# Scratch-tile tags of the router's first-maximum helper in `route_pick`

A Trainium2 kernel in Tile, reviewed for correctness before it was run.

## The reference

~~~python
import math
import jax, jax.numpy as jnp
from jax import lax
import numpy as np
D_MODEL = 1024
BATCH = 1
SEQ = 1024
DEPTH = 1
HEAD_DIM = D_MODEL // 16
GLA_HEADS = 4
GLA_DK = HEAD_DIM // 2
GLA_DV = HEAD_DIM
GLA_GATE_RANK = 16
GLA_GATE_TAU = 16.0
GLA_CHUNK = 64
CONV_CH = 4 * HEAD_DIM
CONV_GROUPS = 4
CONV_WIDTH = 31
DIFF_HEADS = 4
DIFF_D = HEAD_DIM
Q_BLOCK = 128
D_MIX = GLA_HEADS * GLA_DV + CONV_CH + DIFF_HEADS * 2 * DIFF_D
IN_SPLITS = (GLA_HEADS * GLA_DK, GLA_HEADS * GLA_DK, GLA_HEADS * GLA_DV, GLA_GATE_RANK,
             GLA_HEADS * GLA_DV, 2 * CONV_CH, DIFF_HEADS * 2 * DIFF_D,
             DIFF_HEADS * 2 * DIFF_D, DIFF_HEADS * 2 * DIFF_D)
N_IN = sum(IN_SPLITS)
N_GROUPS = 4
EXPERTS_PER_GROUP = 4
N_EXPERTS = N_GROUPS * EXPERTS_PER_GROUP
TOP_K = 2
D_EXPERT = D_MODEL // 4
EPS = 1e-6
kernel_name = 'hymba_style_hybrid_gla_conv_diffattn_hmoe'
def rms_norm(x, g):
    xf = x.astype(jnp.float32)
    y = xf * lax.rsqrt(jnp.mean(xf * xf, axis=-1, keepdims=True) + EPS)
    return (y * g.astype(jnp.float32)).astype(x.dtype)
def gla_mixer(q, k, v, gate_lr, out_gate, w_gate, b_gate, norm_g):
    B, S, _ = q.shape
    dt = q.dtype
    f32 = jnp.float32
    H, DK, DV, C = GLA_HEADS, GLA_DK, GLA_DV, GLA_CHUNK
    nc = S // C
    log_a = jax.nn.log_sigmoid((gate_lr @ w_gate + b_gate).astype(f32)) / GLA_GATE_TAU
    def to_chunks(t, d):
        return t.astype(f32).reshape(B, nc, C, H, d).transpose(1, 0, 3, 2, 4)
    qc = to_chunks(q, DK) * (DK ** -0.5)
    kc = to_chunks(k, DK)
    vc = to_chunks(v, DV)
    gc = to_chunks(log_a, DK)
    causal = jnp.tril(jnp.ones((C, C), dtype=bool))
    def step(state, inp):
        qi, ki, vi, gi = inp
        b = jnp.cumsum(gi, axis=2)
        o_inter = jnp.einsum('bhik,bhkv->bhiv', qi * jnp.exp(b), state)
        diff = b[:, :, :, None, :] - b[:, :, None, :, :]
        decay = jnp.exp(jnp.where(causal[:, :, None], diff, -jnp.inf))
        scores = jnp.einsum('bhik,bhjk,bhijk->bhij', qi, ki, decay)
        o = o_inter + jnp.einsum('bhij,bhjv->bhiv', scores, vi)
        b_last = b[:, :, -1:, :]
        new_state = (jnp.exp(b_last[:, :, 0, :])[..., None] * state
                     + jnp.einsum('bhjk,bhjv->bhkv', ki * jnp.exp(b_last - b), vi))
        return new_state, o
    s0 = jnp.zeros((B, H, DK, DV), f32)
    _, o = lax.scan(step, s0, (qc, kc, vc, gc))
    o = o.transpose(1, 0, 3, 2, 4).reshape(B, S, H, DV)
    o = rms_norm(o, norm_g).reshape(B, S, H * DV)
    o = o * jax.nn.silu(out_gate.astype(f32))
    return o.astype(dt)
def conv_mixer(u, w, b, gn_g, gn_b):
    dt = u.dtype
    a, gt = jnp.split(u, 2, axis=-1)
    z = a * jax.nn.sigmoid(gt)
    zp = jnp.pad(z, ((0, 0), (CONV_WIDTH - 1, 0), (0, 0)))
    y = lax.conv_general_dilated(zp, w[:, None, :].astype(dt), (1,), 'VALID',
                                 dimension_numbers=('NWC', 'WIO', 'NWC'),
                                 feature_group_count=CONV_CH) + b
    B, S, _ = y.shape
    yf = y.astype(jnp.float32).reshape(B, S, CONV_GROUPS, CONV_CH // CONV_GROUPS)
    mu = jnp.mean(yf, axis=-1, keepdims=True)
    var = jnp.mean(jnp.square(yf - mu), axis=-1, keepdims=True)
    yn = ((yf - mu) * lax.rsqrt(var + EPS)).reshape(B, S, CONV_CH)
    yn = yn * gn_g.astype(jnp.float32) + gn_b.astype(jnp.float32)
    return jax.nn.silu(yn).astype(dt)
def diff_attention(q, k, v, qn_g, kn_g, lq1, lk1, lq2, lk2, subln_g, lambda_init):
    B, S, _ = q.shape
    H, D = DIFF_HEADS, DIFF_D
    f32 = jnp.float32
    qh = rms_norm(q.reshape(B, S, H, 2, D), qn_g).transpose(0, 2, 3, 1, 4)
    kh = rms_norm(k.reshape(B, S, H, 2, D), kn_g).transpose(0, 2, 3, 1, 4)
    vh = v.reshape(B, S, H, 2 * D).transpose(0, 2, 1, 3)
    lam = (jnp.exp(jnp.sum(lq1.astype(f32) * lk1.astype(f32)))
           - jnp.exp(jnp.sum(lq2.astype(f32) * lk2.astype(f32))) + lambda_init)
    scale = D ** -0.5
    k_pos = jnp.arange(S)
    def block(i):
        start = i * Q_BLOCK
        qb = lax.dynamic_slice_in_dim(qh, start, Q_BLOCK, axis=3)
        s = jnp.einsum('bhmqd,bhmkd->bhmqk', qb, kh).astype(f32) * scale
        q_pos = start + jnp.arange(Q_BLOCK)
        s = jnp.where(k_pos[None, :] <= q_pos[:, None], s, -jnp.inf)
        p = jax.nn.softmax(s, axis=-1)
        a = p[:, :, 0] - lam * p[:, :, 1]
        return jnp.einsum('bhqk,bhkv->bhqv', a.astype(vh.dtype), vh)
    o = lax.map(block, jnp.arange(S // Q_BLOCK))
    o = o.transpose(1, 0, 3, 2, 4).reshape(B, S, H, 2 * D)
    o = rms_norm(o, subln_g) * (1.0 - lambda_init)
    return o.reshape(B, S, H * 2 * D)
def hier_moe(h, wg, bg, we, be, w_gate, w_up, w_down):
    B, S, D = h.shape
    f32 = jnp.float32
    t = h.reshape(-1, D)
    T = t.shape[0]
    glog = (t @ wg + bg).astype(f32)
    gprob = jax.nn.softmax(glog, axis=-1)
    g_onehot = jax.nn.one_hot(jnp.argmax(glog, axis=-1), N_GROUPS, dtype=f32)
    p_group = jnp.sum(gprob * g_onehot, axis=-1, keepdims=True)
    elog = (t @ we + be).astype(f32).reshape(T, N_GROUPS, EXPERTS_PER_GROUP)
    elog_sel = jnp.einsum('tge,tg->te', elog, g_onehot)
    eprob = jax.nn.softmax(elog_sel, axis=-1)
    top_p, top_i = lax.top_k(eprob, TOP_K)
    top_p = top_p / jnp.sum(top_p, axis=-1, keepdims=True)
    w_local = jnp.sum(jax.nn.one_hot(top_i, EXPERTS_PER_GROUP, dtype=f32) * top_p[..., None], axis=1)
    gates = (g_onehot[:, :, None] * w_local[:, None, :]).reshape(T, N_EXPERTS) * p_group
    gates = gates.astype(t.dtype)
    y = jnp.zeros_like(t)
    for e in range(N_EXPERTS):
        hid = jax.nn.silu(t @ w_gate[e]) * (t @ w_up[e])
        y = y + gates[:, e:e + 1] * (hid @ w_down[e])
    return y.reshape(B, S, D)
def setup_inputs(seed: int = 0) -> dict:
    key = jax.random.key(seed)
    ks = jax.random.split(key, 32)
    L, D, f32 = DEPTH, D_MODEL, jnp.float32
    def nrm(k, shape, scale):
        return jax.random.normal(k, shape, f32) * scale
    def gain(k, shape):
        return 1.0 + 0.02 * jax.random.normal(k, shape, f32)
    return {
        'x': nrm(ks[0], (BATCH, SEQ, D), 1.0),
        'mix_norm_g': gain(ks[1], (L, D)),
        'w_in': nrm(ks[2], (L, D, N_IN), D ** -0.5),
        'gla_gate_w': nrm(ks[3], (L, GLA_GATE_RANK, GLA_HEADS * GLA_DK), GLA_GATE_RANK ** -0.5),
        'gla_gate_b': nrm(ks[4], (L, GLA_HEADS * GLA_DK), 0.1),
        'gla_norm_g': gain(ks[5], (L, GLA_DV)),
        'conv_w': nrm(ks[6], (L, CONV_WIDTH, CONV_CH), CONV_WIDTH ** -0.5),
        'conv_b': nrm(ks[7], (L, CONV_CH), 0.02),
        'conv_norm_g': gain(ks[8], (L, CONV_CH)),
        'conv_norm_b': nrm(ks[9], (L, CONV_CH), 0.02),
        'diff_qnorm_g': gain(ks[10], (L, DIFF_D)),
        'diff_knorm_g': gain(ks[11], (L, DIFF_D)),
        'diff_lq1': nrm(ks[12], (L, DIFF_D), 0.1),
        'diff_lk1': nrm(ks[13], (L, DIFF_D), 0.1),
        'diff_lq2': nrm(ks[14], (L, DIFF_D), 0.1),
        'diff_lk2': nrm(ks[15], (L, DIFF_D), 0.1),
        'diff_subln_g': gain(ks[16], (L, 2 * DIFF_D)),
        'w_out': nrm(ks[17], (L, D_MIX, D), D_MIX ** -0.5),
        'ffn_norm_g': gain(ks[18], (L, D)),
        'router_group_w': nrm(ks[19], (L, D, N_GROUPS), D ** -0.5),
        'router_group_b': nrm(ks[20], (L, N_GROUPS), 0.01),
        'router_expert_w': nrm(ks[21], (L, D, N_EXPERTS), D ** -0.5),
        'router_expert_b': nrm(ks[22], (L, N_EXPERTS), 0.01),
        'expert_w_gate': nrm(ks[23], (L, N_EXPERTS, D, D_EXPERT), D ** -0.5),
        'expert_w_up': nrm(ks[24], (L, N_EXPERTS, D, D_EXPERT), D ** -0.5),
        'expert_w_down': nrm(ks[25], (L, N_EXPERTS, D_EXPERT, D), D_EXPERT ** -0.5),
    }
def reference(x, mix_norm_g, w_in, gla_gate_w, gla_gate_b, gla_norm_g, conv_w, conv_b,
              conv_norm_g, conv_norm_b, diff_qnorm_g, diff_knorm_g, diff_lq1, diff_lk1,
              diff_lq2, diff_lk2, diff_subln_g, w_out, ffn_norm_g, router_group_w,
              router_group_b, router_expert_w, router_expert_b, expert_w_gate, expert_w_up,
              expert_w_down):
    offsets = [int(o) for o in np.cumsum(IN_SPLITS)[:-1]]
    for l in range(DEPTH):
        hn = rms_norm(x, mix_norm_g[l])
        proj = hn @ w_in[l]
        gq, gk, gv, glr, gog, cu, dq, dk, dv = jnp.split(proj, offsets, axis=-1)
        o_gla = gla_mixer(gq, gk, gv, glr, gog, gla_gate_w[l], gla_gate_b[l], gla_norm_g[l])
        o_conv = conv_mixer(cu, conv_w[l], conv_b[l], conv_norm_g[l], conv_norm_b[l])
        lambda_init = 0.8 - 0.6 * math.exp(-0.3 * l)
        o_diff = diff_attention(dq, dk, dv, diff_qnorm_g[l], diff_knorm_g[l], diff_lq1[l],
                                diff_lk1[l], diff_lq2[l], diff_lk2[l], diff_subln_g[l], lambda_init)
        mix = jnp.concatenate([o_gla, o_conv, o_diff], axis=-1)
        x = x + mix @ w_out[l]
        x = x + hier_moe(rms_norm(x, ffn_norm_g[l]), router_group_w[l], router_group_b[l],
                         router_expert_w[l], router_expert_b[l], expert_w_gate[l],
                         expert_w_up[l], expert_w_down[l])
    return x
_drawn_inputs = setup_inputs
def setup_inputs(seed=0):
    import zlib
    import numpy as np
    out = dict(_drawn_inputs(seed))
    spreads = {}
    factors = {'gla_norm_g': 21.328,
     'conv_norm_g': 19.207,
     'conv_norm_b': 20.334,
     'diff_qnorm_g': 2.893,
     'diff_knorm_g': 3.466,
     'diff_lq2': 21.727,
     'diff_subln_g': 12.736,
     'router_group_b': 28.717,
     'router_expert_b': 27.687,
     'ffn_norm_g': 5.191}
    for name, (base, spread) in spreads.items():
        noise = np.random.default_rng([zlib.crc32(name.encode()), seed]).standard_normal(out[name].shape)
        drawn = base * np.exp(spread * noise) if base else spread * noise
        out[name] = __import__('jax').numpy.asarray(drawn.astype(out[name].dtype))
    for name, factor in factors.items():
        out[name] = (out[name] * factor).astype(out[name].dtype)
    return out
~~~

## The kernel before

This version deadlocked:

~~~text
DeadlockException: Deadlock detected!
Tile mx_6621 (needed by I-6623, InstActivation from kernel.py::77) is waiting for a slot of tag 'mx' (without tag= or offset=, a tile's tag is its name) of pool 'outp' (bufs=4); all of that tag's slots are held by mx_6367, mx_6368, mx_6452, mx_6453.
Tile o_6412 (needed by I-6413, InstTensorScalarPtr from kernel.py::761) is waiting for a slot of tag 'o' (without tag= or offset=, a tile's tag is its name) of pool 'rt' (bufs=2); all of that tag's slots are held by o_6379, o_6402.
Tile mraw_7760 (needed by I-7761, InstDMACopy from kernel.py::924) is waiting for a slot of tag 'mraw' (without tag= or offset=, a tile's tag is its name) of pool 'mrawA' (bufs=2); all of that tag's slots are held by mraw_6448, mraw_6450.
Tile mw0_7609 (needed by I-7611, InstActivation from kernel.py::77) is waiting for a slot of tag 'mw0' (without tag= or offset=, a tile's tag is its name) of pool 'mwA' (bufs=2); all of that tag's slots are held by mw0_6436, mw0_6442.
If the tiles on a line above must be live at the same time, raise bufs= for their tag or give some of them another tag.
  line 1202, in kernel: with _tile.TileContext(nc, schedule_with_timeline_sim=True) as tc:
~~~

Parts that the change does not touch are left out, as marked.

~~~python
import math
from contextlib import ExitStack
import concourse.bass as bass
import concourse.tile as tile
from concourse import mybir
from concourse._compat import with_exitstack
from concourse.masks import make_identity
FT = mybir.dt.float32
FR = mybir.dt.float32r
BF = mybir.dt.bfloat16
I32 = mybir.dt.int32
AF = mybir.ActivationFunctionType
OP = mybir.AluOpType
AX = mybir.AxisListType
S = 1024
D = 1024
NT = 8
KT = 8
EPS = 1e-6
NE = 16
NOV = 15
OV_ALWAYS = 8
GLA_FILL = 10
PAGE2 = 3
LATER = 300
RAW_B = 6
FILLS = ((10, 8, 6, 6), (12, 10, 10, 10), (18, 12, 12, 12), (24, 14, 14, 14))
OFF_Q, OFF_K, OFF_V, OFF_LR, OFF_OG = 0, 128, 256, 512, 528
OFF_CA, OFF_CG, OFF_DQ, OFF_DK, OFF_DV = 784, 1040, 1296, 1808, 2320
R_CG, R_CB, R_CBIAS, R_CW, R_QG, R_KG, R_SUB, R_GLA, R_FG, R_END = 0, 2, 4, 6, 68, 69, 70, 71, 72, 80
# ... lines 31 to 54 left out
def rstd_small(K, pool, ss, n, name, out=None):
    nc = K.nc
    shape = list(ss.shape)
    y = pool.tile(shape, FT, name=name + "y", tag="rs_y")
    nc.scalar.activation(y, ss, AF.Ln, scale=1.0 / n, bias=K.eps)
    nc.scalar.activation(y, y, AF.Exp, scale=-0.5)
    v = pool.tile(shape, FT, name=name + "v", tag="rs_v")
    nc.vector.tensor_scalar(v, ss, 1.0 / n, EPS, op0=OP.mult, op1=OP.add)
    a = pool.tile(shape, FT, name=name + "a", tag="rs_a")
# ... lines 64 to 67 left out
    return out
def sigmoid(K, out, src):
    nc = K.nc
    nc.scalar.activation(out, src, AF.Abs)
    nc.scalar.activation(out, out, AF.Exp, scale=-1.0)
    nc.scalar.activation(out, out, AF.Ln, bias=1.0)
    nc.vector.scalar_tensor_tensor(out, src, 0.0, out, op0=OP.min, op1=OP.subtract)
    nc.scalar.activation(out, out, AF.Exp)
def split(K, hi, lo, src, eng=None):
    K.nc.scalar.activation(hi, src, AF.Copy)
    (eng or K.nc.vector).tensor_tensor(lo, src, hi.bitcast(FT), op=OP.subtract)
def passes(hs, hm):
    return ((hs[0], hm[0]), (hs[0], hm[1]), (hs[1], hm[0]))
def setup(K):
    nc, c = K.nc, K.consts
    I = K.inp
    rows = K.gp.tile([R_END, 128], FT, name="prow")
# ... lines 85 to 95 left out
    pt = K.psum.tile([128, 4, 128], FT, name="ptp", tag="tr")
    nc.tensor.transpose(pt[:, 0, :R_END], rows, K.ident[:R_END, :R_END])
    K.par = c.tile([128, R_END], FT, name="par")
    nc.vector.tensor_copy(K.par, pt[:, 0, :R_END])
    K.qg = c.tile([128, 1], FT, name="qg")
    nc.vector.tensor_scalar(K.qg, K.par[:, R_QG:R_QG + 1], 0.125, None, op0=OP.mult)
    K.subg = c.tile([128, 1], FT, name="subg")
    nc.vector.tensor_scalar(K.subg, K.par[:, R_SUB:R_SUB + 1], 0.8, None, op0=OP.mult)
    K.identb = c.tile([128, 128], BF, name="identb")
    nc.vector.tensor_copy(K.identb, K.ident)
    K.maskb = c.tile([128, 128], BF, name="maskb")
# ... lines 107 to 109 left out
    K.u16 = c.tile([128, 128], FT, name="u16")
# ... lines 111 to 113 left out
    lam = K.gp.tile([128, 4, 64], FT, name="lam")
    for i, nm in enumerate(("diff_lq1", "diff_lk1", "diff_lq2", "diff_lk2")):
        nc.scalar.dma_start(lam[:, i, :], bcast(I[nm].rearrange("o d -> (o d)"), 128))
    lp = K.gp.tile([128, 2, 64], FT, name="lamp")
    lv = lam.rearrange("p (a b) d -> p a b d", b=2)
    nc.vector.tensor_tensor(lp, lv[:, :, 0, :], lv[:, :, 1, :], op=OP.mult)
    ls = K.gp.tile([128, 2], FT, name="lams")
    nc.vector.tensor_reduce(ls, lp, axis=AX.X, op=OP.add)
    le = K.gp.tile([128, 2], FT, name="lame")
    nc.scalar.activation(le, ls, AF.Exp)
    K.nlam = c.tile([128, 1], FT, name="nlam")
    ld = K.gp.tile([128, 1], FT, name="lamd")
# ... lines 126 to 130 left out
def norm_start(K):
    nc = K.nc
    K.ident = K.consts.tile([128, 128], FT, name="ident")
    nc.scalar.preload_act_table_set("natural_log_exp_and_others")
    make_identity(nc, K.ident)
    K.eps = K.consts.tile([128, 1], FT, name="eps")
# ... lines 137 to 139 left out
    K.gmix = K.rowp.tile([128, D], FT, name="gmix", tag="grow")
    nc.scalar.dma_start(K.gmix, bcast(K.inp["mix_norm_g"].rearrange("o d -> (o d)"), 128))
    K.hn = []
    for p in range(4):
        K.hn.append((K.big.tile([128, KT, 256], FR, name=f"hnh{p}", tag="big"),
                     K.big.tile([128, KT, 256], FR, name=f"hnl{p}", tag="big")))
def norm_tile(K, i):
    nc = K.nc
    x = K.x[i]
    j = K.gp.tile([128, D], FT, name="xsq", tag="g1k", bufs=2)
    ss = K.small.tile([128, 1], FT, name="ss")
# ... lines 151 to 155 left out
    for q in range(2):
        pt = K.psum.tile([128, 4, 128], FT, name="pt", tag="tr")
# ... lines 158 to 160 left out
def load_w(K, cols, eng=None):
# ... lines 162 to 165 left out
    for q in range(4):
        raw = K.wraw.tile([128, 2, 384], FT, name="wraw")
# ... lines 168 to 171 left out
        hi = K.wsp.tile([128, 2, 384], FR, name="wh")
        lo = K.wsp.tile([128, 2, 384], FR, name="wl")
# ... lines 174 to 194 left out
def gla_proj(K, gp):
# ... lines 196 to 198 left out
    wh = gp.tile([128, 16, 128], FR, name="w2h", tag="ST").rearrange("p (k a) b -> p k (a b)", k=8)
    W2 = []
    for q in range(4):
        raw = K.wraw.tile([128, 2, 384], FT, name="wraw")
        nc.sync.dma_start(raw[:, :, :256], K.inp["w_in"][0].rearrange("(k p) c -> p k c", p=128)[:, 2 * q:2 * q + 2,
                                                                                         OFF_OG:OFF_CA])
        if q % 2 == 0:
            wl = gp.tile([128, 4, 256], FR, name="w2l", tag="qx", bufs=2)
# ... lines 207 to 213 left out
    K.gog = gp.tile([128, NT, 256], FT, name="gog")
    K.lr = lr = gp.tile([128, NT, 16], FT, name="lr")
    norm_tile(K, 0)
    norm_tile(K, 1)
    for i in range(NT):
        ps = K.psum.tile([128, 512], FT, name="psA", tag="acc", bufs=2)
# ... lines 220 to 224 left out
        ps = K.psum.tile([128, 512], FT, name="psA", tag="acc", bufs=2)
        run(proj_tok(K, W2, 256, i, ps))
        og = gp.tile([128, 256], FT, name="ogr", bufs=2)
        nc.vector.tensor_copy(og, ps[:, :256])
        th = gp.tile([128, 256], FT, name="ogt", bufs=2)
# ... lines 230 to 235 left out
    K.gw = gw = gp.tile([17, 128], FT, name="gw")
# ... lines 237 to 240 left out
    for p in range(4):
        ps = K.psum.tile([128, 512], FT, name="psA", tag="acc", bufs=2)
        yield from proj_ch(K, W3, 0, p, ps[:, :256])
        nc.scalar.activation(K.gq[:, p * 256:(p + 1) * 256], ps[:, :256], AF.Copy, scale=32.0 ** -0.5)
        ps = K.psum.tile([128, 512], FT, name="psA", tag="acc", bufs=2)
        yield from proj_ch(K, W3, 128, p, ps[:, :256])
        nc.scalar.activation(K.gk[:, p * 256:(p + 1) * 256], ps[:, :256], AF.Copy)
def gla_gates(K, gp, F):
    nc = K.nc
    lr, gw = K.lr, K.gw
    for q in range(2):
        pt = K.psum.tile([128, 4, 128], FT, name="pt", tag="tr")
# ... lines 253 to 256 left out
    for q in range(2):
        pz = K.psum.tile([128, 4, 128], FT, name="pz", tag="tr")
# ... lines 259 to 261 left out
        e = gp.tile([128, 4, 128], FT, name="sp", tag="g512", bufs=3)
# ... lines 263 to 268 left out
    for q in range(2):
        pb = K.psum.tile([128, 512], FT, name="pb", tag="tr")
# ... lines 271 to 275 left out
def gla_masks(K, gp):
    nc = K.nc
    K.glm = {}
    for s in (64, 32, 16, 8, 4, 2, 1):
        nb = 64 // s
        f = gp.tile([128, nb, s], FT, name="lmf", tag="lmf", bufs=2)
# ... lines 282 to 286 left out
        m = gp.tile([128, nb, s], I32, name=f"lm{s}")
        nc.vector.tensor_copy(m, f)
        K.glm[s] = m
    K.hind = gp.tile([128, 4], FT, name="hind")
# ... lines 291 to 296 left out
    for b in range(2):
        t = gp.tile([128, 4, 4, 64], FT, name="qx", tag="qx", bufs=2)
        nc.gpsimd.memset(t, 0.0)
        K.qx.append(t)
def gla_half(K, gp, hf, st, F):
# ... lines 302 to 304 left out
    qk = gp.tile([128, 512], FT, name="qk", tag="g512", bufs=3)
    nc.vector.tensor_tensor(qk, q, k, op=OP.mult)
    pd = K.psum.tile([128, 512], FT, name="pd", tag="tr")
# ... lines 308 to 310 left out
    dg = gp.tile([128, 16], FT, name="dg", bufs=2)
    nc.vector.tensor_copy(dg, pd[:, :16])
    ST = gp.tile([128, 16, 128], FT, name="ST")
    nc.vector.tensor_tensor(ST, K.ident.unsqueeze(1).to_broadcast([128, 16, 128]),
                            dg.unsqueeze(2).to_broadcast([128, 16, 128]), op=OP.mult)
    for li, s in enumerate((64, 32, 16, 8, 4, 2, 1)):
        n4 = 4 * 64 // s
        bv = b.rearrange("p (n t s) -> p n t s", t=2, s=s)
        dd = gp.tile([128, 512], FT, name="dd", tag="g512", bufs=3)
# ... lines 320 to 324 left out
        kl = gp.tile([128, 512], FT, name="kl", bufs=2)
# ... lines 326 to 333 left out
        pl = K.psum.tile([128, 1024], FT, name="pl", tag="sc")
# ... lines 335 to 341 left out
    eb = gp.tile([128, 512], FT, name="eb", tag="g512", bufs=3)
    nc.scalar.activation(eb, b, AF.Exp)
    qb = gp.tile([128, 512], FT, name="qb")
    nc.vector.tensor_tensor(qb, q, eb, op=OP.mult)
    db = gp.tile([128, 512], FT, name="db", tag="g512", bufs=3)
# ... lines 347 to 351 left out
    pk = K.psum.tile([128, 4, 128], FT, name="pk", tag="tr")
# ... lines 353 to 355 left out
    kh = gp.tile([128, 4, 128], FT, name="kh")
    nc.scalar.activation(kh, pk, AF.Copy)
    dec = gp.tile([128, 4], FT, name="dec", bufs=2)
    nc.scalar.activation(dec, b3[:, :, 127], AF.Exp)
    pu = K.psum.tile([128, 1024], FT, name="pu", tag="sc")
# ... lines 361 to 363 left out
    um = gp.tile([128, 4, 4, 64], FT, name="um", tag="g1k", bufs=2)
# ... lines 365 to 367 left out
    for c in range(4):
# ... lines 369 to 371 left out
        else:
            ns = gp.tile([128, 256], FT, name="state", bufs=4)
            nc.vector.scalar_tensor_tensor(ns, states[-1], dec[:, c:c + 1], u, op0=OP.mult, op1=OP.add)
            states.append(ns)
    last = gp.tile([128, 256], FT, name="stlast")
    nc.vector.tensor_copy(last, states[-1])
    F.fill(20 * 256)
    po = K.psum.tile([128, 16, 64], FT, name="po", tag="sc")
    pof = po.rearrange("p a d -> p (a d)")
    for c in range(4):
        first = c % 2 == 0
        if states[c] is not None:
            nc.tensor.matmul(pof[:, c * 256:(c + 1) * 256], qb[:, c * 128:(c + 1) * 128], states[c], start=first,
                             stop=False)
            first = False
        for h in range(4):
            nc.tensor.matmul(po[:, c * 4 + h, :], ST[:, c * 4 + h, :], K.gvt[hf * 4 + c][:, h * 64:(h + 1) * 64],
                             start=first, stop=(c % 2 == 1 and h == 3))
            first = False
    on = gp.tile([128, 16, 64], FT, name="on", tag="g1k", bufs=2)
    nc.scalar.activation(on, po, AF.Square)
    ss = gp.tile([128, 16], FT, name="oss", bufs=2)
    nc.vector.tensor_reduce(ss, on, axis=AX.X, op=OP.add)
    r = rstd_small(K, gp, ss, 64, "go")
    nc.vector.tensor_tensor(on, po, r.unsqueeze(2).to_broadcast([128, 16, 64]), op=OP.mult)
    onf = on.rearrange("p a d -> p (a d)")
    nc.gpsimd.tensor_tensor(onf, onf, K.gog[:, hf * 4:hf * 4 + 4, :].rearrange("p a d -> p (a d)"), op=OP.mult)
    F.fill(48 * 256 if hf == 0 else 72 * 256)
    for m in range(2):
        pt = K.psum.tile([128, 4, 128], FT, name="pt", tag="tr")
# ... lines 402 to 406 left out
def conv_proj(K, cp):
    nc = K.nc
    K.z = K.mix[:, 6:8, :]
    for ct in range(2):
        W = load_w(K, [(OFF_CG + ct * 128, OFF_CG + ct * 128 + 128), (OFF_CA + ct * 128, OFF_CA + ct * 128 + 128)],
                   nc.vector)
        for p in range(4):
            ps = K.psum.tile([128, 512], FT, name="psA", tag="acc", bufs=2)
            yield from proj_ch(K, W, 0, p, ps[:, :256])
            th = cp.tile([128, 512], FT, name="cth", tag="cn", bufs=2)[:, :256]
            sigmoid(K, th, ps[:, :256])
            ps = K.psum.tile([128, 512], FT, name="psA", tag="acc", bufs=2)
            yield from proj_ch(K, W, 128, p, ps[:, :256])
            nc.vector.tensor_tensor(K.z[:, ct, p * 256:(p + 1) * 256], th, ps[:, :256], op=OP.mult)
def conv_taps(K, cp, ct):
    nc = K.nc
    W = 31
# ... lines 424 to 426 left out
    for t in range(W - 1):
# ... lines 428 to 430 left out
        else:
            for a, b in ((sh, 512), (512, 1024)):
                tm = cp.tile([128, 512], FT, name="ctm")
# ... lines 434 to 436 left out
def conv_norm(K, cp, ct):
    nc = K.nc
    for hf in range(2):
        cs = slice(hf * 512, hf * 512 + 512)
        y = K.mix[:, 2 + ct, cs]
        pm = K.psum.tile([128, 512], FT, name="pm", tag="tr")
        nc.tensor.matmul(pm, K.bo, y, start=True, stop=True)
        nc.vector.tensor_tensor(y, y, pm, op=OP.subtract)
        sq = cp.tile([128, 512], FT, name="csq", tag="cn", bufs=2)
        nc.scalar.activation(sq, y, AF.Square)
        yield
        pv = K.psum.tile([128, 512], FT, name="pv", tag="tr")
# ... lines 449 to 452 left out
        a = cp.tile([128, 512], FT, name="ca", tag="cn", bufs=2)
# ... lines 454 to 462 left out
def conv_const(K, cp):
    nc = K.nc
    K.bo = bo = cp.tile([128, 128], FT, name="bo")
# ... lines 466 to 472 left out
def head_start(K, ap, h):
    H = Head()
# ... lines 475 to 478 left out
def head_proj(K, ap, H, p):
# ... lines 480 to 485 left out
    if p % 2 == 0:
        H.kT[half] = [ap.tile([128, 512], FR, name="kT", bufs=6) for _ in range(2)]
        H.vv[half] = [ap.tile([128, 4, 128], FR, name="vv", bufs=6) for _ in range(2)]
    kT, vv = H.kT, H.vv
    pss = []
    st = K.small.tile([128, 2, 4], FT, name="qkss")
    for u in range(2):
        i = 2 * p + u
        ps = K.psum.tile([128, 512], FT, name="psA", tag="acc", bufs=2)
# ... lines 495 to 499 left out
        qk = ap.tile([128, 4, 64], FT, name="qkr", bufs=3)
        nc.scalar.activation(qk, ps[:, :256].rearrange("p (a b) -> p a b", a=4), AF.Copy)
        split(K, vv[half][0][:, i % 4, :], vv[half][1][:, i % 4, :], ps[:, 256:384])
        sq = ap.tile([128, 4, 64], FT, name="qksq", bufs=1)
# ... lines 504 to 510 left out
    def finish():
        pt = K.psum.tile([128, 4, 128], FT, name="ptq", tag="tr")
# ... lines 513 to 516 left out
        qT = H.qT[p] = [ap.tile([128, 256], FR, name="qT", bufs=4) for _ in range(2)]
        kd = [kT[half][e][:, (p % 2) * 256:(p % 2) * 256 + 256] for e in range(2)]
        for dst, src, g in ((qT, pt[:, 0:2, :], K.qg), (kd, pt[:, 2:4, :], K.par[:, R_KG:R_KG + 1])):
            sf = src.rearrange("p a b -> p (a b)")
            nc.scalar.activation(dst[0], sf, AF.Copy, scale=g)
            nc.vector.scalar_tensor_tensor(dst[1], sf, g, dst[0].bitcast(FT), op0=OP.mult, op1=OP.subtract)
    K.pending = finish
def head_attn(K, ap, H, p, F, prev_tail, fills, nxt, after=None):
# ... lines 525 to 527 left out
    sums = ap.tile([128, 2, 2], FT, name="sums", bufs=2)
    E = {}
    def scores(u):
        i = 2 * p + u
        n = (i + 1) * 128
        if n <= 512:
            sp = K.psum.tile([128, 1024], FT, name="sc", tag="sc")
            scs = [sp[:, m * 512:m * 512 + 512] for m in range(2)]
        else:
            scs = [K.psum.tile([128, 1024], FT, name="sc", tag="sc") for _ in range(2)]
# ... lines 538 to 548 left out
        for m in range(2):
            nm = K.small.tile([128, 1], FT, name="nm")
            nc.vector.tensor_reduce(nm, scs[m][:, :n], axis=AX.X, op=OP.max, negate=True)
            e = ap.tile([128, 1024], FT, name="e", tag="E", bufs=3)
            nc.scalar.activation(e[:, :n], scs[m][:, :n], AF.Exp, bias=nm, accum_out=sums[:, u, m:m + 1])
            es.append(e)
        rc = K.small.tile([128, 1], FT, name="rc")
        nc.vector.reciprocal(rc, sums[:, u, 1:2])
        cc = K.small.tile([128, 1], FT, name="cc")
# ... lines 558 to 560 left out
    def trans(u):
        i = 2 * p + u
        for j0 in range(0, i + 1, 4):
            nj = min(4, i + 1 - j0)
            if p < 2:
                pa = K.psum.tile([128, 8, 128], FT, name="pa", tag="sc")
            else:
                pa = K.psum.tile([128, 4, 128], FT, name="pa", tag="tr")
            for j in range(nj):
                nc.tensor.transpose(pa[:, j, :], E[u][:, (j0 + j) * 128:(j0 + j + 1) * 128], K.ident)
            for jj in range(0, nj, 2):
                w = min(2, nj - jj)
                key = (j0 + jj) // 2
                if key not in aT:
                    aT[key] = [ap.tile([128, 2, 256], FR, name="aT", bufs=8) for _ in range(2)]
# ... lines 576 to 591 left out
    po = K.psum.tile([128, 512], FT, name="poT", tag="acc", bufs=2)
# ... lines 593 to 595 left out
            nc.tensor.matmul(po[:, c0:256], a[:, j % 4, :], b[:, j % 2, c0:], start=(j == 0 and t == 0),
                             stop=(j == 2 * p + 1 and t == 2))
    oT = ap.tile([128, 256], FT, name="oT", bufs=1)
    nc.scalar.activation(oT, po[:, :256], AF.Copy)
    on = ap.tile([128, 2, 128], FT, name="on2", bufs=1)
    def tail1():
        pt = K.psum.tile([128, 4, 128], FT, name="pto", tag="tr")
        os = K.small.tile([128, 2], FT, name="os")
        osq = ap.tile([128, 128], FT, name="osq2", bufs=1)
        for u in range(2):
            nc.tensor.transpose(pt[:, u, :], oT[:, u * 128:u * 128 + 128], K.ident)
        nc.scalar.activation(on, pt[:, :2, :], AF.Copy)
        for u in range(2):
            nc.scalar.activation(osq, on[:, u, :], AF.Square, accum_out=os[:, u:u + 1])
        r1 = K.small.tile([128, 2], FT, name="r1")
        nc.vector.reciprocal(r1, sums[:, :, 0])
        vr = K.small.tile([128, 2], FT, name="vr")
        nc.vector.tensor_tensor(vr, r1, r1, op=OP.mult)
        nc.vector.tensor_tensor(vr, vr, os, op=OP.mult)
        rr = rstd_small(K, K.small, vr, 128, "os")
        nc.vector.tensor_tensor(rr, rr, r1, op=OP.mult)
        for u in range(2):
            nc.vector.tensor_scalar(on[:, u, :], on[:, u, :], rr[:, u:u + 1], None, op0=OP.mult)
    def tail2():
        pt2 = K.psum.tile([128, 4, 128], FT, name="pto2", tag="tr")
        for u in range(2):
            nc.tensor.transpose(pt2[:, u, :], on[:, u, :], K.ident)
        nc.scalar.activation(K.mix[:, 4 + h, p * 256:(p + 1) * 256], pt2[:, 0:2, :].rearrange("p a b -> p (a b)"),
                             AF.Copy, scale=K.subg)
    return tail1, tail2
def load_wout(K, q):
    nc = K.nc
    w = K.inp["w_out"][0].rearrange("(k p) c -> p k c", p=128)
    hi = K.big.tile([128, 2, 1024], FR, name=f"woh{q}", tag="big")
    lo = K.big.tile([128, 2, 1024], FR, name=f"wol{q}", tag="big")
    for k in range(2):
        for c in (slice(0, 512), slice(512, 1024)):
            raw = K.wraw.tile([128, 2, 384], FT, name="wraw").rearrange("p a b -> p (a b)")[:, :512]
            nc.sync.dma_start(raw, w[:, 2 * q + k, c])
            split(K, hi[:, k, c], lo[:, k, c], raw, nc.gpsimd)
    K.wo.append((hi, lo))
    return
    yield
def out_consts(K):
    nc = K.nc
    K.gffn = K.op.tile([128, D], FT, name="gffn")
    nc.scalar.dma_start(K.gffn, bcast(K.inp["ffn_norm_g"].rearrange("o d -> (o d)"), 128))
    K.wr = wr = K.op.tile([128, KT, 20], FT, name="wr")
    nc.scalar.dma_start(wr[:, :, :4], K.inp["router_group_w"][0].rearrange("(k p) c -> p k c", p=128))
    nc.scalar.dma_start(wr[:, :, 4:], K.inp["router_expert_w"][0].rearrange("(k p) c -> p k c", p=128))
    nc.vector.tensor_tensor(wr, wr, K.par[:, R_FG:R_FG + 8].unsqueeze(2).to_broadcast([128, KT, 20]), op=OP.mult)
    K.rb = rb = K.op.tile([128, 20], FT, name="rb")
    nc.scalar.dma_start(rb[:, :4], bcast(K.inp["router_group_b"].rearrange("o d -> (o d)"), 128))
    nc.scalar.dma_start(rb[:, 4:], bcast(K.inp["router_expert_b"].rearrange("o d -> (o d)"), 128))
    K.ot = {}
class OutTile:
    pass
def out_prep(K, i, page):
    nc = K.nc
    T = K.ot[i] = OutTile()
    T.ts = slice(i * 128, i * 128 + 128)
    T.mx = [K.op.tile([128, KT, 128], FR, name="mx", bufs=4) for _ in range(2)]
    split(K, T.mx[0], T.mx[1], K.mix[:, :, T.ts])
    T.h = page.tile([128, D], FT, name="h", tag="pg")
    nc.sync.dma_start(T.h, K.inp["x"][0, T.ts, :])
def out_proj(K, i, page, big, at):
    nc = K.nc
    T = K.ot[i]
    mx, h = T.mx, T.h
    pb = K.psum.tile([128, 1024], FT, name="psO2", tag="sc") if big else None
    T.ss = K.op.tile([128, 2], FT, name="hs", bufs=2)
    T.r = K.op.tile([128, 1], FT, name="hr", bufs=4)
    for c in range(2):
        ps = pb[:, c * 512:(c + 1) * 512] if big else K.psum.tile([128, 512], FT, name="psO", tag="acc", bufs=2)
        for k in range(KT):
            for t, (a, b) in enumerate(passes(mx, K.wo[k // 2])):
                nc.tensor.matmul(ps, a[:, k, :], b[:, k % 2, c * 512:(c + 1) * 512], start=(k == 0 and t == 0),
                                 stop=(k == KT - 1 and t == 2))
                for fn in at.get(c * 24 + k * 3 + t, ()):
                    fn()
                yield 512
        if c == 0:
            T.tt = page.tile([128, D], FT, name="tt", tag="pg")
        cs = slice(c * 512, (c + 1) * 512)
        nc.vector.tensor_tensor(h[:, cs], ps, h[:, cs], op=OP.add)
        nc.scalar.activation(T.tt[:, cs], h[:, cs], AF.Square, accum_out=T.ss[:, c:c + 1])
    nc.sync.dma_start(K.out[T.ts, :], h)
    s = K.small.tile([128, 1], FT, name="hsum")
    nc.vector.tensor_tensor(s, T.ss[:, 0:1], T.ss[:, 1:2], op=OP.add)
    rstd_small(K, K.small, s, D, "hr", T.r)
    if i == NT - 1:
        return
    nc.vector.scalar_tensor_tensor(T.tt, h, T.r, K.gffn, op0=OP.mult, op1=OP.mult)
    nc.scalar.dma_start(K.td[T.ts, :], T.tt)
def out_last(K):
    nc = K.nc
    T = K.ot[NT - 1]
    nc.gpsimd.tensor_scalar(T.tt, T.h, T.r, None, op0=OP.mult)
    nc.gpsimd.tensor_tensor(T.tt, T.tt, K.gffn, op=OP.mult)
    nc.gpsimd.dma_start(K.td[T.ts, :], T.tt)
def out_tr(K, i, page, cs=(0, 1)):
    nc = K.nc
    T = K.ot[i]
    if 0 in cs:
        T.hT = page.tile([128, KT, 128], FT, name="hT", tag="pg")
    for c in cs:
        pt = K.psum.tile([128, 4, 128], FT, name="pt", tag="tr")
        for k in range(4):
            nc.tensor.transpose(pt[:, k, :], T.h[:, (c * 4 + k) * 128:(c * 4 + k + 1) * 128], K.ident)
        nc.scalar.activation(T.hT[:, c * 4:c * 4 + 4, :], pt, AF.Copy)
def out_logits(K, i, ks=range(KT)):
    nc = K.nc
    T = K.ot[i]
    if 0 in ks:
        T.pl = K.psum.tile([128, 512], FT, name="plg", tag="tr")
    for k in ks:
        nc.tensor.matmul(T.pl[:, :20], T.hT[:, k, :], K.wr[:, k, :], start=(k == 0), stop=(k == KT - 1))
    if KT - 1 in ks:
        T.L = K.op.tile([128, 20], FT, name="L", bufs=4)
        nc.vector.scalar_tensor_tensor(T.L, T.pl[:, :20], T.r, K.rb, op0=OP.mult, op1=OP.add)
def route_consts(K):
    nc, c = K.nc, K.rcp
    K.first4 = c.tile([128, 4], FT, name="first4")
    nc.gpsimd.iota(K.first4, pattern=[[-1, 4]], base=8, channel_multiplier=0, allow_small_or_imprecise_dtypes=True)
    K.iota = c.tile([128, 128], FT, name="iota")
    nc.gpsimd.iota(K.iota, pattern=[[1, 128]], base=0, channel_multiplier=0, allow_small_or_imprecise_dtypes=True)
    K.k128 = c.tile([128, 7], FT, name="k128")
    nc.gpsimd.iota(K.k128, pattern=[[128, 7]], base=128, channel_multiplier=0, allow_small_or_imprecise_dtypes=True)
    K.low = c.tile([128, 16, 16], FT, name="low")
    nc.gpsimd.memset(K.low, 1.0)
    nc.gpsimd.affine_select(K.low, K.low, pattern=[[1, 16], [-1, 16]], compare_op=OP.is_gt, fill=0.0, base=0,
                            channel_multiplier=0)
    K.tri = c.tile([128, 128], BF, name="tri")
    nc.gpsimd.memset(K.tri, 1.0)
    nc.gpsimd.affine_select(K.tri, K.tri, pattern=[[1, 128]], compare_op=OP.is_gt, fill=0.0, base=0,
                            channel_multiplier=-1)
    K.ones = c.tile([128, 128], BF, name="ones")
    nc.gpsimd.memset(K.ones, 1.0)
    K.pay = c.tile([128, NT, 2, 2], FT, name="pay")
    tok1 = c.tile([128, NT], FT, name="tok1")
    nc.gpsimd.iota(tok1, pattern=[[128, NT]], base=1, channel_multiplier=1, allow_small_or_imprecise_dtypes=True)
    nc.vector.tensor_copy(K.pay[:, :, :, 0], tok1.unsqueeze(2).to_broadcast([128, NT, 2]))
    K.pidx = c.tile([128, 1], FT, name="pidx")
    nc.gpsimd.iota(K.pidx, pattern=[[1, 1]], base=0, channel_multiplier=1, allow_small_or_imprecise_dtypes=True)
    K.dummy = c.tile([128, 1], FT, name="dummy")
    nc.vector.tensor_scalar(K.dummy, K.pidx, float(S + 1), None, op0=OP.add)
    K.O = c.tile([128, NT, 2, 4, 4], FT, name="O")
    K.rank = c.tile([128, NT, 2], FT, name="rank")
    K.seen = c.tile([128, NT + 1, 16], BF, name="seen")
    nc.vector.memset(K.seen[:, 0, :], 0.0)
    K.pi = K.psum.tile([128, 512], FT, name="pi", tag="acc", bufs=2)
def route_pick(K, i):
    nc, c = K.nc, K.rt
    v = nc.vector
    T = K.ot[i]
    L = T.L
    gl = L[:, :4]
    def t(shape, name, dt=FT):
        return c.tile(shape, dt, name=name)
    def first(src, m):
        e = t([128, 4], "e")
        v.scalar_tensor_tensor(e, src, m, K.first4, op0=OP.is_equal, op1=OP.mult)
        f = t([128, 1], "f")
        v.tensor_reduce(f, e, axis=AX.X, op=OP.max)
        o = t([128, 4], "o")
        v.tensor_scalar(o, e, f, None, op0=OP.is_equal)
        return o
    gm = t([128, 1], "gm")
    v.tensor_reduce(gm, gl, axis=AX.X, op=OP.max)
    go = first(gl, gm)
    es = t([128, 4, 4], "es")
    v.tensor_tensor(es, L[:, 4:].rearrange("p (g e) -> p g e", g=4), go.unsqueeze(2).to_broadcast([128, 4, 4]),
                    op=OP.mult)
    el = t([128, 4], "el")
    v.tensor_reduce(el, es.rearrange("p g e -> p e g"), axis=AX.X, op=OP.add)
    nem = t([128, 1], "nem")
    v.tensor_reduce(nem, el, axis=AX.X, op=OP.max, negate=True)
    esum = t([128, 1], "esum")
    nc.scalar.activation(el, el, AF.Exp, bias=nem, accum_out=esum)
    ngm = t([128, 1], "ngm")
    v.tensor_scalar(ngm, gm, -1.0, None, op0=OP.mult)
    ge = t([128, 4], "ge")
    gs = t([128, 1], "gs")
    nc.scalar.activation(ge, gl, AF.Exp, bias=ngm, accum_out=gs)
    v.reciprocal(esum, esum)
    v.tensor_scalar(el, el, esum, None, op0=OP.mult)
    m1 = t([128, 1], "m1")
    v.tensor_reduce(m1, el, axis=AX.X, op=OP.max)
    o1 = first(el, m1)
    el2 = t([128, 4], "el2")
    v.scalar_tensor_tensor(el2, o1, -2.0, el, op0=OP.mult, op1=OP.add)
    m2 = t([128, 1], "m2")
    v.tensor_reduce(m2, el2, axis=AX.X, op=OP.max)
    o2 = first(el2, m2)
    oo = t([128, 4], "oo")
    v.tensor_tensor(oo, o1, o2, op=OP.add)
    g44 = go.unsqueeze(2).to_broadcast([128, 4, 4])
    T.M = c.tile([128, 4, 4], BF, name="M", bufs=3)
    v.tensor_tensor(T.M, g44, oo.unsqueeze(1).to_broadcast([128, 4, 4]), op=OP.mult)
    for s, o in ((0, o1), (1, o2)):
        v.tensor_tensor(K.O[:, i, s], g44, o.unsqueeze(1).to_broadcast([128, 4, 4]), op=OP.mult)
    pg = t([128, 1], "pgr")
    v.reciprocal(pg, gs)
    den = t([128, 1], "den")
    v.tensor_tensor(den, m1, m2, op=OP.add)
    v.reciprocal(den, den)
    v.tensor_tensor(den, den, pg, op=OP.mult)
    T.rhs = c.tile([128, 2, 2, 16], FT, name="rhs", bufs=3)
    for s, m in ((0, m1), (1, m2)):
        v.tensor_tensor(K.pay[:, i, s, 1:2], m, den, op=OP.mult)
        Of = K.O[:, i, s].rearrange("p g e -> p (g e)")
        v.tensor_tensor(T.rhs[:, s], Of.unsqueeze(1).to_broadcast([128, 2, 16]),
                        K.pay[:, i, s, :].unsqueeze(2).to_broadcast([128, 2, 16]), op=OP.mult)
    v.tensor_tensor(K.seen[:, i + 1, :], K.seen[:, i, :], T.M.rearrange("p g e -> p (g e)"), op=OP.add)
def route_rank(K, i):
    nc, c = K.nc, K.rt
    v = nc.vector
    T = K.ot[i]
    pr = K.psum.tile([128, 512], FT, name="pr", tag="acc", bufs=2)
    nc.tensor.matmul(pr[:, :16], K.tri, T.M.rearrange("p g e -> p (g e)"), start=True, stop=(i == 0))
    if i:
        nc.tensor.matmul(pr[:, :16], K.ones, K.seen[:, i, :], start=False, stop=True)
    tmp = c.tile([128, 2, 16], FT, name="qtmp")
    v.tensor_tensor(tmp, K.O[:, i].rearrange("p s g e -> p s (g e)"),
                    pr[:, :16].unsqueeze(1).to_broadcast([128, 2, 16]), op=OP.mult)
    v.tensor_reduce(K.rank[:, i, :], tmp, axis=AX.X, op=OP.add)
    T.oh = c.tile([128, 2, 128], FT, name="oh")
    for s in range(2):
        v.tensor_scalar(T.oh[:, s, :], K.iota, K.rank[:, i, s:s + 1], None, op0=OP.is_equal)
def route_slot(K, i):
    T = K.ot[i]
    for s in range(2):
        K.nc.tensor.matmul(K.pi[:, :32], T.oh[:, s, :], T.rhs[:, s].rearrange("p a e -> p (a e)"),
                           start=(i == 0 and s == 0), stop=(i == NT - 1 and s == 1))
def tables(K, pi, n, name):
    nc, v = K.nc, K.nc.vector
    tk = K.rt.tile([128, 16], FT, name="tk")[:, :n]
    v.tensor_scalar(tk, pi[:, :n], -1.0, None, op0=OP.add)
    g = K.rc.tile([128, n], I32, name=name + "g")
    v.tensor_scalar(g, tk, 0.0, None, op0=OP.max)
    w = K.rc.tile([128, n], FT, name=name + "w")
    v.tensor_copy(w, pi[:, n:2 * n])
    ng = K.rt.tile([128, 16], FT, name="ng")[:, :n]
    v.tensor_scalar(ng, tk, 0.0, K.dummy, op0=OP.is_lt, op1=OP.mult)
    s = K.rc.tile([128, n], I32, name=name + "s")
    v.tensor_tensor(s, tk, ng, op=OP.add)
    return [(g[:, a:a + 1], s[:, a:a + 1], w[:, a:a + 1]) for a in range(n)]
def route_over(K):
    nc, c = K.nc, K.rt
    v = nc.vector
    def T(shape, name, dt=FT):
        return c.tile(shape, dt, name=name, bufs=1)
    def P(shape, name, dt=FT):
        return K.rc.tile(shape, dt, name=name)
    def bc(a, shape):
        return a.to_broadcast(shape)
    A = NT * 2
    pn = K.psum.tile([128, 512], FT, name="pn", tag="acc", bufs=2)
    nc.tensor.matmul(pn[:, :16], K.ones, K.seen[:, NT, :], start=True, stop=True)
    cm = T([128, 16, 7], "cm")
    v.tensor_tensor(cm, bc(pn[:, :16].unsqueeze(2), [128, 16, 7]), bc(K.k128.unsqueeze(1), [128, 16, 7]), op=OP.is_gt)
    ov = T([128, 16], "ov")
    v.tensor_reduce(ov, cm, axis=AX.X, op=OP.add)
    vm = K.mp.tile([128, D], FT, name="y", bufs=2)[:, :256].rearrange("p (a b) -> p a b", b=16)
    v.tensor_tensor(vm, K.low, bc(ov.unsqueeze(1), [128, 16, 16]), op=OP.mult)
    ve = T([128, 16], "ve")
    v.tensor_reduce(ve, vm, axis=AX.X, op=OP.add)
    vend = T([128, 16], "vend")
    v.tensor_tensor(vend, ve, ov, op=OP.add)
    Oa = K.O.rearrange("p t s g e -> p (t s) (g e)")
    v.tensor_tensor(vm, Oa, bc(ve.unsqueeze(1), [128, A, 16]), op=OP.mult)
    q1 = T([128, A], "q1")
    v.tensor_reduce(q1, vm, axis=AX.X, op=OP.add)
    ri = T([128, A], "ri", I32)
    v.tensor_copy(ri, K.rank.rearrange("p t s -> p (t s)"))
    lc = T([128, 2, A], "lc", I32)
    v.tensor_scalar(lc[:, 0, :], ri, 127, None, op0=OP.bitwise_and)
    v.tensor_scalar(lc[:, 1, :], ri, 7, None, op0=OP.arith_shift_right)
    lf = T([128, 2, A], "lf")
    v.tensor_copy(lf, lc)
    v.tensor_tensor(q1, q1, lf[:, 1, :], op=OP.add)
    t2 = T([128, A], "t2")
    v.scalar_tensor_tensor(t2, lf[:, 1, :], 1.0, q1, op0=OP.min, op1=OP.mult)
    oht = K.mp.tile([128, D], FT, name="y", bufs=2)
    oht, ohp = oht[:, :A * NOV].rearrange("p (a t) -> p a t", t=NOV), oht[:, A * NOV:3 * A * NOV].rearrange(
        "p (a b t) -> p a b t", b=2, t=NOV)
    v.tensor_tensor(oht, bc(K.iota[:, 1:NOV + 1].unsqueeze(1), [128, A, NOV]), bc(t2.unsqueeze(2), [128, A, NOV]),
                    op=OP.is_equal)
    pay = K.pay.rearrange("p t s a -> p (t s) a")
    for a in range(2):
        v.tensor_tensor(ohp[:, :, a, :], oht, bc(pay[:, :, a:a + 1], [128, A, NOV]), op=OP.mult)
    ohl = raw_tile(K).rearrange("p (a b) -> p a b", b=128)
    v.tensor_tensor(ohl, bc(K.iota.unsqueeze(1), [128, A, 128]), bc(lf[:, 0, :].unsqueeze(2), [128, A, 128]),
                    op=OP.is_equal)
    ce = K.mp.tile([128, D], FT, name="y", bufs=2)[:, :NOV * 16].rearrange("p (a b) -> p a b", b=16)
    v.tensor_tensor(ce, bc(vend.unsqueeze(1), [128, NOV, 16]), bc(K.iota[:, :NOV].unsqueeze(2), [128, NOV, 16]),
                    op=OP.is_le)
    eid = T([128, NOV], "eid")
    v.tensor_reduce(eid, ce, axis=AX.X, op=OP.add)
    v.tensor_scalar(eid, eid, 15.0, 128.0, op0=OP.min, op1=OP.mult)
    K.widx = P([128, NOV], "widx", I32)
    v.tensor_scalar(K.widx, eid, K.pidx, None, op0=OP.add)
    K.nov = P([128, 1], "nov", I32)
    v.tensor_copy(K.nov, vend[:, 15:16])
    yield
    pi = K.psum.tile([128, 512], FT, name="pio", tag="acc", bufs=2)
    for a in range(A):
        nc.tensor.matmul(pi[:, :2 * NOV], ohl[:, a, :], ohp[:, a].rearrange("p a t -> p (a t)"), start=(a == 0),
                         stop=(a == A - 1))
    K.slots += tables(K, pi, NOV, "o")
    yield
def raw_tile(K):
    rp = K.ring[K.nraw if K.nraw < 4 else 2 + (K.nraw - 2) % (len(K.ring) - 2)]
    K.nraw += 1
    return rp.tile([128, 2048], FT, name="mraw")
def mw_pair(K):
    mp = K.mwring[K.nmw % len(K.mwring)]
    K.nmw += 1
    return [mp.tile([128, 4, 2, 256], FR, name=f"mw{x}") for x in range(2)]
class Expert:
    def __init__(self, K, e, dyn=None):
        self.K, self.e, self.dyn = K, e, dyn
        self.raws, self.W = [], []
    def load(self, a):
        K, nc = self.K, self.K.nc
        s = K.inp[("expert_w_gate", "expert_w_up", "expert_w_down")[a]][0]
        raw = raw_tile(K)
        if self.dyn is None:
            nc.sync.dma_start(raw, s[self.e].rearrange("(p k) f -> p (k f)", p=128))
        else:
            rows = s.rearrange("e (p k) f -> (e p) (k f)", p=128)
            nc.gpsimd.indirect_dma_start(out=raw, out_offset=None, in_=rows,
                                         in_offset=bass.IndirectOffsetOnAxis(ap=K.widx[:, self.dyn:self.dyn + 1], axis=0))
        self.raws.append(raw)
    def split_gu(self, eng=(None,) * 4):
        K = self.K
        for hf in range(2):
            t = mw_pair(K)
            for a in range(2):
                src = self.raws[a][:, hf * 1024:(hf + 1) * 1024].rearrange("p (k f) -> p k f", k=4)
                split(K, t[0][:, :, a, :], t[1][:, :, a, :], src, eng[hf * 2 + a])
            self.W.append(t)
    def split_d(self, eng=(None, None)):
        K = self.K
        t = mw_pair(K)
        for k in range(2):
            f = [z.rearrange("p a b c -> p (a b c)")[:, k * 1024:(k + 1) * 1024] for z in t]
            split(K, f[0], f[1], self.raws[2][:, k * 1024:(k + 1) * 1024], eng[k])
        self.W.append(t)
    def all(self):
        for a in range(3):
            self.load(a)
        self.split_gu()
        self.split_d((None, self.K.nc.gpsimd))
def moe_gather(K, j):
    nc = K.nc
    xg = K.page.tile([128, D], FT, name="xg", tag="pg")
# ... lines 953 to 955 left out
def moe_xt(K, xg):
    nc = K.nc
    xT = [K.op.tile([128, KT, 128], FR, name="xT", tag="mx", bufs=4) for _ in range(2)]
    xv = xg.rearrange("p (d k) -> p k d", k=KT)
    for q in range(2):
        pt = K.psum.tile([128, 4, 128], FT, name="pt", tag="tr")
# ... lines 962 to 965 left out
def moe_gu(K, W, xT, j):
    nc, mp = K.nc, K.mp
    ps = K.psum.tile([128, 512], FT, name="pgu", tag="acc", bufs=2)
# ... lines 969 to 972 left out
    sg = mp.tile([128, 256], FT, name="sg", bufs=2)
    nc.scalar.activation(sg, ps[:, :256], AF.Silu)
    hid = mp.tile([128, 256], FT, name="hid", bufs=2)
    nc.vector.tensor_tensor(hid, sg, ps[:, 256:], op=OP.mult)
    return hid
def moe_ht(K, hid):
    nc, mp = K.nc, K.mp
    hv = hid.rearrange("p (d k) -> p k d", k=2)
    pt = K.psum.tile([128, 4, 128], FT, name="pth", tag="tr")
    for k in range(2):
        nc.tensor.transpose(pt[:, k, :], hv[:, k, :], K.ident)
    hT = [mp.tile([128, 2, 128], FR, name="hT", bufs=4) for _ in range(2)]
    split(K, hT[0], hT[1], pt[:, :2, :])
    return hT
def moe_down(K, W, hT, j):
    nc, mp = K.nc, K.mp
    y = mp.tile([128, D], FT, name="y", bufs=2)
    wd = [z.rearrange("p a b c -> p (a b c)").rearrange("p (k d) -> p k d", k=2) for z in W[2]]
    py = K.psum.tile([128, 1024], FT, name="py", tag="sc")
# ... lines 992 to 1032 left out
def pool(K, st, name, bufs=1, space=None, side=None):
# ... lines 1034 to 1040 left out
    return st.enter_context(K.tc.tile_pool(**kw))
@with_exitstack
def hybrid_kernel(ctx, tc, inp, out):
    K = Ctx()
    K.tc, K.nc, K.inp, K.out = tc, tc.nc, inp, out
    nc = K.nc
    ps = ctx.enter_context(tc.tile_pool(name="psum", bufs=2, space=bass.MemoryType.PSUM))
# ... lines 1048 to 1051 left out
    K.td = dram.tile([S, D], FT, name="td")
# ... lines 1053 to 1056 left out
    F = Filler()
# ... lines 1058 to 1060 left out
    K.mix = K.mixp.tile([128, 8, S], FT, name="mix")
# ... lines 1062 to 1129 left out
    A = pool(K, so, "mrawA", 2, side="right")
# ... lines 1131 to 1134 left out
    zt = page.tile([128, D], FT, name="zt", tag="pg")
# ... lines 1136 to 1149 left out
    L = NT - 1
# ... lines 1151 to 1169 left out
    with ExitStack() as s1:
        mwB = pool(K, s1, "mwB", 2)
        K.mp = pool(K, s1, "mp")
        B = pool(K, s1, "mrawB", RAW_B)
# ... lines 1174 to 1184 left out
_INS = ['x', 'mix_norm_g', 'w_in', 'gla_gate_w', 'gla_gate_b', 'gla_norm_g', 'conv_w', 'conv_b', 'conv_norm_g',
# ... lines 1186 to 1188 left out
def kernel(**inputs):
# ... lines 1190 to 1196 left out
    for name in _INS:
        a = _np.ascontiguousarray(inputs[name])
        arrays[f"in_{name}_dram"] = a
        args[name] = nc.dram_tensor(f"in_{name}_dram", a.shape, _mybir.dt.from_np(a.dtype), kind="ExternalInput").ap()
    out = nc.dram_tensor("out_0_dram", (S + 128, D), _mybir.dt.float32, kind="ExternalOutput").ap()
# ... lines 1202 to 1206 left out
~~~

## The change

The router picks a group and two experts per token by marking the first position that equals a maximum. The helper `first` does this three times per token tile, and its three results must all stay live until the one-hot masks are built. The change gives each call a prefix (`g`, `a`, `b`), so each call's `e`, `f` and `o` tiles have their own slots in pool `rt`. The arithmetic stays the same and the slot wait on `o` goes away.

~~~diff
--- before.py
+++ after.py
@@ -751,19 +751,19 @@
     L = T.L
     gl = L[:, :4]
     def t(shape, name, dt=FT):
         return c.tile(shape, dt, name=name)
-    def first(src, m):
-        e = t([128, 4], "e")
+    def first(src, m, x):
+        e = t([128, 4], x + "e")
         v.scalar_tensor_tensor(e, src, m, K.first4, op0=OP.is_equal, op1=OP.mult)
-        f = t([128, 1], "f")
+        f = t([128, 1], x + "f")
         v.tensor_reduce(f, e, axis=AX.X, op=OP.max)
-        o = t([128, 4], "o")
+        o = t([128, 4], x + "o")
         v.tensor_scalar(o, e, f, None, op0=OP.is_equal)
         return o
     gm = t([128, 1], "gm")
     v.tensor_reduce(gm, gl, axis=AX.X, op=OP.max)
-    go = first(gl, gm)
+    go = first(gl, gm, "g")
     es = t([128, 4, 4], "es")
     v.tensor_tensor(es, L[:, 4:].rearrange("p (g e) -> p g e", g=4), go.unsqueeze(2).to_broadcast([128, 4, 4]),
                     op=OP.mult)
     el = t([128, 4], "el")
@@ -780,14 +780,14 @@
     v.reciprocal(esum, esum)
     v.tensor_scalar(el, el, esum, None, op0=OP.mult)
     m1 = t([128, 1], "m1")
     v.tensor_reduce(m1, el, axis=AX.X, op=OP.max)
-    o1 = first(el, m1)
+    o1 = first(el, m1, "a")
     el2 = t([128, 4], "el2")
     v.scalar_tensor_tensor(el2, o1, -2.0, el, op0=OP.mult, op1=OP.add)
     m2 = t([128, 1], "m2")
     v.tensor_reduce(m2, el2, axis=AX.X, op=OP.max)
-    o2 = first(el2, m2)
+    o2 = first(el2, m2, "b")
     oo = t([128, 4], "oo")
     v.tensor_tensor(oo, o1, o2, op=OP.add)
     g44 = go.unsqueeze(2).to_broadcast([128, 4, 4])
     T.M = c.tile([128, 4, 4], BF, name="M", bufs=3)
~~~

## The check

The check is the build for the chip, then a run in the instruction-level simulator with its race detector on. The run must end, and the outputs must be finite and agree with the reference within bounds. The ways it can end:

A. it passes
B. a data race: two accesses to the same memory (SBUF, PSUM or DRAM) that nothing orders, a PSUM bank conflict among them
C. a semaphore race: a wait that different increments can meet, or an increment or clear that is not ordered with a wait and can change what the wait sees
D. deadlock or hang: instructions wait on each other for ever, whether the build finds the cycle, the simulator stops, or the run times out
E. NaN or inf turns up in an output or on the way
F. wrong values: finite, but they differ from the reference by more than the check allows
G. a read of memory that was never written or still holds another tile's data, or an access out of bounds
H. the build refuses the kernel: no space, an operand or instruction that the hardware rules do not allow, or a check of the builder such as low-precision accumulation
I. the chip stops the program with an error

## The review, before the run

**The reported wait.** Pool `rt` has two slots per tag. The old code wrote three `o` tiles in one `route_pick`: `go`, `o1`, `o2`. `go` is read late through `g44`, and `o1` is read by `oo` and the `K.O` loop. Both are therefore live when `o2` is first written, so 3 live tiles met 2 slots. This matches o_6412 waiting on o_6379 and o_6402. Afterwards `go`, `ao` and `bo` each get one tile per token tile, with two slots each.

**The other three waits in the message.** These look like consequences.
- `route_rank` multiplies by `T.M`, which needs `oo` and so `o2`. Its `pr` waits for `T.M`. A stuck `pr` can hold back the matmuls of `out_proj`, so `out_proj` does not finish and `mx` is not released.
- `mw0_7609` waits for the first expert's weights to be consumed, which needs routing. `mraw_7760` waits for splits into those weight tiles.

None of the three shows an independent cycle, although the driver lines that order them are not shown.

**New tag names.** They are `ge, gf, go, ae, af, ao, be, bf, bo`. One collides with an existing tag: `ge = t([128, 4], "ge")`, the exponent output. Both are [128, 4] FT. The helper's `ge` is last read by `tensor_scalar(o, e, f, ...)`, before the activation that writes the second one. Two slots alternate helper, exp, helper, exp. The exp output is never read; only its `gs` accumulator is. There is no third live tile and no cycle. No other name in `rt` matches (`gm`, `gs`, `oo`, `oh`, `tk`, `ng`, the `route_over` tags).

**Space.** The tags `e, f, o, ge` become nine, five more. At two slots of an assumed 32 padded bytes, that is about 320 bytes per partition. The kernel is tight: `mix` takes 32 KiB, the split output weights 64 KiB, `mwA` 32 KiB, plus `mx`, pages and raws. An overflow is possible but would need almost no slack.

**PSUM.** `tr` takes 2 banks, `acc` 2 and `sc` 2×2, which makes 8. `K.pi` keeps one `acc` bank from `route_slot(0)` until `tables` reads it, leaving one for `pr`. With `K.pi` holding its bank, a `pr` issued inside an open `psO` group in `acc` would have to wait for that `psO` to drain. The `big` path moves `psO` to `sc`. `K.pi` sets `start` only at `i == 0 and s == 0`, in its own bank, so no other group clears its bits.

**Other reuse.** In `route_over`, three `y` tiles share two slots. `vm` is last read into `q1`, before `ce` needs its slot; `oht` stays live until the `pio` matmuls. That fits. `T.M` and `T.rhs` have three slots and `T.oh` two, each consumed by `route_rank` or `route_slot`.

**Numerics and indices.** `first4` is 8, 7, 6, 5, so `max` picks the earliest tie, as argmax does. `el2` subtracts 2 from the chosen probability, which removes it. `den` is the group probability divided by `m1 + m2`. `tri` counts earlier tokens strictly, and bf16 counts up to 8 in `seen` are exact. An empty slot gives −1 + `dummy` = S + p, inside the S + 128 output rows. `A*128` is 2048 and `3*A*NOV` is 720, so both fit.

**Races.** Ordering on the renamed tiles comes from tracked tile accesses, and no manual semaphore is touched.

**Least trusted place.** The unseen driver that calls `route_pick`, `route_rank`, `route_slot` and `out_prep` at chosen points. The old build stopped at the first `route_pick` chain it could not finish, so later slot pressure on `acc`, `mx`, `pg` or `mraw` is untested. Everything visible there can drain.

Chances: A 0.54, B 0.05, C 0.02, D 0.19, E 0.02, F 0.07, G 0.03, H 0.07, I 0.01.

Forecast: A

## The result

The version passed the check.

## Why

**What decides it.** The two versions shown differ only in the tile names inside `first` and in its three calls. The earlier one ended in "Deadlock detected!" and this one passed. The nine names therefore account for the change of outcome, and no version with only some of them is shown.

**The cycle that went away.** The message's numbers can be counted against the code, since tiles and instructions share one sequence.
- From o_6379, each tile and instruction of `route_pick` down to the second `first` takes one number, and o_6402 falls exactly on its `o`.
- Counting on through `el2`, `m2`, `e` and `f`, o_6412 falls on the third `o`.

So the three are `go`, `o1` and `o2` of one call, in that code order. The first two hold, and the third waits.

The holders could not leave. `v.tensor_tensor(oo, o1, o2, op=OP.add)` reads `o1` and needs `o2`. `T.M` reads `go` through `g44` and needs `oo`. Three live tiles met two slots, so any call would have stuck by itself.

**Why the new tags suffice.** `go`, `ao` and `bo` each receive one tile per call, with two slots each. No call waits for a slot held by its own later work, and a tile of an earlier call is freed once all its reads, those for `oo`, `T.M` and `K.O` among them, are done.

The `e` and `f` tiles were never the trouble. `e` is last read by `v.tensor_scalar(o, e, f, None, op0=OP.is_equal)` in the same helper, and so is `f`.

**The one shared name.** `first(src, m, "g")` makes a tile tagged `ge`, and so does `ge = t([128, 4], "ge")`. Both are [128, 4] FT. In code order the helper's tile is last read before the activation writes the other, and nothing reads the exponent tile (only its accumulator `gs`). Two slots therefore hold both without a cycle.

**The other three lines of the message.** The waits on `mx`, `mraw` and `mw0` vanished with no edit to their pools, so they needed the stuck router. The path by which each hung on it is not settled. A `pr` waiting for `T.M` ahead of later tiles of tag `acc` is a likely link, but the message names no `acc` tile.

**Ordering, values and space.** The edit touches no semaphore. Accesses to the renamed tiles are ordered through their tracked reads and writes. The arithmetic is unchanged: `K.first4` still favours the earliest maximum, and `el2` still takes 2 off the first choice. The five added tags fitted, as the build went through.

**Nearby variants, by count.** Prefixing only `e` and `f` would leave three live `o` tiles on two slots and the same cycle; this is not run. Giving `o1` and `o2` one tag apart from `go` would, by count, still fit; also not run.

**Not settled.** The schedule has an unknown margin on `acc`, `mx` and the weight pools. Whether raising `bufs` to 3 for `o` alone would also pass is not run.

## On a chip

The edit changes scratch slots, and with them waits and possibly the schedule, but no arithmetic, so it adds little that is new for a chip run. The router picks experts by comparing values that came through Exp, and the Trainium skill's "ScalarE: Activation LUTs" page measures errors of up to 165 ULP for exp; nothing shown says how closely the simulator follows those tables, so near-ties between experts stay open. No timing is shown.

## The review in hindsight

The forecast of A was right. The step that decided it was the liveness count: "3 live tiles met 2 slots", followed by one tile per call for each of `go`, `ao` and `bo`. It also found the only name collision in the code shown, `ge`, and closed it by last reads instead of assuming prefixes are unique.

The reading of the other three waits as consequences was argued through a stuck `pr` for `mx` and through the expert weights for `mw0` and `mraw`; the pass confirms the conclusion but not those particular paths. The review could have been firmer on the cause. Counting the numbers from o_6379 to o_6402 and o_6412 puts all three in a single `route_pick` call, which proves the call blocked itself without help from the driver. It does not show that nothing else waits later, so some weight on D was fair.

## What to carry to other kernels

When a helper is called several times and its results outlive the call, count the results alive at once against the slots of the one tag they share; count the helper's temporaries the same way (here each is last read inside the helper). When prefixes are added to tags, check the new names against every existing tag of the pool, and check the last read wherever two meet. In a deadlock message with several waits, look first for one that closes on itself within a single call; here the others went away with it.
